# A change to a kernel

A Trainium2 kernel in raw Bass. Each change is traced through the code before it is run; then its result is given, and at the end why.

## The inputs

From the reference program:

~~~python
D_MODEL = 1024
BATCH = 1
SEQ = 256
DEPTH = 2
DEC_BATCH = 8
DEC_SEQ = 8
PAST_LEN = 2048
PAGE_SIZE = 128
PLE_DIM = 256
W_POOL = 512
POOL_WINDOWS = (2, 4, 8, 16)
N_POOL_GROUPS = 4
POOL_GROUP = W_POOL // N_POOL_GROUPS
POOL_BUF = max(POOL_WINDOWS) - 1
W_SCONV = 512
SCONV_K = 3
W_CCONV = 512
CCONV_K = 31
D_FF = 2816
N_BRANCH = 3
IN_COLS = W_POOL + 3 * W_SCONV + 2 * W_CCONV + N_BRANCH * D_MODEL
EPS = 1e-6
kernel_name = "hybrid_pool_shortconv_conformer_decoder_step"
~~~

The reference program's inputs, by name, type and shape:

~~~text
x_prompt: float32 [1, 256, 1024]
x_sample: float32 [8, 8, 1024]
p_prompt: float32 [2, 1, 256, 256]
p_sample: float32 [2, 8, 8, 256]
state_pool: float32 [2, 8, 15, 512]
state_sconv: float32 [2, 8, 2, 512]
state_cconv: float32 [2, 8, 30, 512]
g_f1_pre: float32 [2, 1024]
w_f1_gate: float32 [2, 1024, 2816]
w_f1_up: float32 [2, 1024, 2816]
w_f1_down: float32 [2, 2816, 1024]
g_f1_post: float32 [2, 1024]
g_mix_pre: float32 [2, 1024]
w_in: float32 [2, 1024, 6144]
pool_w: float32 [2, 4, 128, 128]
pool_scale: float32 [2, 512]
w_pool_out: float32 [2, 512, 1024]
sc_conv: float32 [2, 3, 512]
w_sc_out: float32 [2, 512, 1024]
cf_conv: float32 [2, 31, 512]
cf_conv_b: float32 [2, 512]
cf_ln_g: float32 [2, 512]
cf_ln_b: float32 [2, 512]
w_cf_out: float32 [2, 512, 1024]
w_o: float32 [2, 1024, 1024]
g_mix_post: float32 [2, 1024]
g_f2_pre: float32 [2, 1024]
w_f2_gate: float32 [2, 1024, 2816]
w_f2_up: float32 [2, 1024, 2816]
w_f2_down: float32 [2, 2816, 1024]
g_f2_post: float32 [2, 1024]
g_ple_pre: float32 [2, 1024]
w_ple_gate: float32 [2, 1024, 1024]
w_ple_proj: float32 [2, 256, 1024]
g_ple_post: float32 [2, 1024]
g_final: float32 [1024]
~~~

## The kernel

This version passes the check below. Parts that the changes do not touch are left out, as marked.

~~~python
from contextlib import ExitStack
import concourse.bass as bass
from concourse import mybir
F32 = mybir.dt.float32
F32R = mybir.dt.float32r
ALU = mybir.AluOpType
ACT = mybir.ActivationFunctionType
P = 128
DEPTH = 2
D = 1024
DFF = 2816
W = 512
PLE = 256
SEQ, NSEQ, SLEN = 256, 8, 8
T = SEQ + NSEQ * SLEN
TPAD = 384
DT, FT, WT, PT = D // P, DFF // P, W // P, PLE // P
EPS = 1e-6
CK, SK, WMAX = 31, 3, 16
CH, SH, AH = CK - 1, SK - 1, WMAX - 1
def padded(h):
    return h + SEQ + NSEQ * (h + SLEN)
PHASES = [("f1_up", FT // 2, DT), ("f1_dn", DT // 2, FT // 2),
# ... lines 24 to 28 left out
PAIRS = {n: p for n, p, _ in PHASES}
# ... lines 30 to 39 left out
_SQ = [("post1", DT), ("pre1", DT), ("ln", WT), ("post2", DT), ("pre2", DT),
       ("post3", DT), ("pre3", DT), ("post4", DT), ("pre4", DT)]
SQ0 = {n: sum(k for _, k in _SQ[:i]) for i, (n, _) in enumerate(_SQ)}
NSQ = sum(k for _, k in _SQ)
STAT = {n: i for i, (n, _) in enumerate(_SQ)}
NSTAT = len(_SQ)
X0 = {"b1": 0, "m": DT, "b2": 2 * DT, "b3": 3 * DT, "b4": 4 * DT}
NX = 5 * DT
# ... lines 48 to 56 left out
_COLS = [("g_f1_post", DT), ("g_mix_pre", DT), ("g_mix_post", DT), ("g_f2_pre", DT), ("g_f2_post", DT),
         ("g_ple_pre", DT), ("g_ple_post", DT), ("g_next", DT), ("pool_scale", WT), ("cf_conv_b", WT),
         ("cf_ln_g", WT), ("cf_ln_b", WT), ("sc_conv", SK * WT), ("cf_conv", CK * WT)]
COL = {n: sum(k for _, k in _COLS[:i]) for i, (n, _) in enumerate(_COLS)}
NCOL = sum(k for _, k in _COLS)
# ... lines 62 to 66 left out
def trunk(nc, x, par, side, early, streams, y, states):
    with ExitStack() as ctx:
        def sb(name, cols, dt=F32, where=ctx):
            return where.enter_context(nc.sbuf_tensor(name, [P, *cols], dt))
        def sem(name):
            return ctx.enter_context(nc.semaphore(name))
# ... lines 73 to 81 left out
        sg = sb("sg", [RING3, T])
        sq = sb("sq", [2, T])
# ... lines 84 to 86 left out
        cur = sb("cur", [NCOL])
# ... lines 88 to 99 left out
        with ExitStack() as ffn:
            mid_hi = sb("mid_hi", [FT, T], F32R, ffn)
            mid_lo = sb("mid_lo", [FT, T], F32R, ffn)
# ... lines 103 to 106 left out
        cc = sb("cc", [WT, T])
        y0_hi = sb("y0_hi", [WT, T], F32R)
        y0_lo = sb("y0_lo", [WT, T], F32R)
        y1_hi = sb("y1_hi", [WT, T], F32R)
        y1_lo = sb("y1_lo", [WT, T], F32R)
        gate = sb("gate", [DT, T])
        win = sb("win", [2, padded(AH)])
        pmf = sb("pmf", [T])
        ps = ctx.enter_context(nc.psum_tensor("ps", [P, 8, 512], F32))
        STATB = 7
        bc = ps[:, STATB, 64:64 + T]
        FIRST_BANKS = (4, 5, 6, 3)
        loaded = sem("loaded")
        raw_in = [sem("raw_in0"), sem("raw_in1")]
        early_in = sem("early_in")
        side_in = sem("side_in")
        const_ready = sem("const_ready")
        w_hi = sem("w_hi")
        w_lo = sem("w_lo")
# ... lines 126 to 131 stand in the diff
        rinv_ready = sem("rinv_ready")
        bc_full = sem("bc_full")
        rb_ready = sem("rb_ready")
# ... lines 135 to 138 left out
        x_ready = sem("x_ready")
        sig = sem("sig")
        swi = sem("swi")
        mid_ready = sem("mid_ready")
# ... lines 143 to 151 left out
        pw_hi_ready = sem("pw_hi_ready")
        poolw_done = sem("poolw_done")
# ... lines 154 to 167 stand in the diff
        y_ready = sem("y_ready")
        tick = sem("tick")
        block = ctx.enter_context(nc.Block())
        def v_half(L, ph, pair, j):
            return L * NHALF + 4 * (PAIR0[ph] + pair) + j + 1
# ... lines 173 to 181 stand in the diff
            return L * NSIG + SIG0[name] + m + 1
        def prompt(t):
# ... lines 184 to 190 left out
        def part(i, buf, hist_rows, tile, at):
            row = buf[:, tile, :]
            return pad_sample(row, hist_rows, at) if i else pad_prompt(row, hist_rows, at)
        def tok(i, row):
            return sample(row) if i else prompt(row)
# ... lines 196 to 210 stand in the diff
                sp.wait_ge(pw_split, L * 2 + 2)
                sp.dma_start(hist[:, 0:PT * T + WT * P], early[bass.ds(L, 1), :, :].rearrange("a p n -> (a p) n")).then_inc(early_in, 16)
                for ph, n, _ in PHASES:
                    if ph == "f1_dn":
                        sp.wait_ge(pw_split, L * 2 + 4)
# ... lines 216 to 226 stand in the diff
                whi, wlo = w_hi_sb[:, w, n:n + P], w_lo_sb[:, w, n:n + P]
                pe.matmul(out, whi, rhs_hi, start=start, stop=False, skip_group_check=True)
                pe.matmul(out, whi, rhs_lo, start=False, stop=False, skip_group_check=True)
# ... lines 230 to 251 stand in the diff
                        products(ps[:, FIRST_BANKS[j], 0:T], j, k * P, x_hi[:, k, :], x_lo[:, k, :], k == 0, False)
                for j in range(4):
                    for k in range(half, DT):
                        if j == 0:
# ... lines 256 to 295 stand in the diff
                    for c in range(2):
                        q = 2 * j + c
                        pe.wait_ge(moved, v_moved(L, ph, q) - 4)
                        for k in range(kt):
                            mm = products(ps[:, q % 4, 0:T], j, k * 2 * P + c * P, rhs_hi[:, k, :], rhs_lo[:, k, :],
# ... lines 301 to 317 stand in the diff
                pe.wait_ge(yb_ready, L * WT + WT)
                narrow(L, "out0", WT, y0_hi, y0_lo)
                pair_of_x(L, "gate1", 0, v_moved(L, "gate1", 0))
# ... lines 321 to 364 stand in the diff
                if j % 2 == 0:
                    act.wait_ge(raw_in[j // 2], (L * NPAIR + PAIR0[ph] + pair + 1) * 16)
                act.wait_ge(halves_done, v_half(L, ph, pair, j))
# ... lines 368 to 389 stand in the diff
                    act.activation(x_hi[:, m, :], h[:, m, :], ACT.Copy,
                                   scale=cur[:, COL[gain] + m:COL[gain] + m + 1]).then_inc(xhi_ready, 1)
                    square(h[:, m, :], L, name, m, m % 2)
# ... lines 393 to 401 stand in the diff
            def up_step(L, ph, nxt, pair, prev_pair):
                for j in range(4):
                    split(L, nxt, pair, j)
                    if j % 2 == 1:
# ... lines 406 to 415 stand in the diff
                up_step(L, up, dn, 0, PAIRS[up] - 1)
# ... lines 417 to 434 left out
            def gates(L, ph, group, name, m0, nxt, pair):
                for j in range(4):
                    split(L, nxt, pair, j)
# ... lines 438 to 458 stand in the diff
                act.wait_ge(par_ready, L + 1)
                ffn(L, "f1_up", "f1_dn", "glu", "post1", "g_f1_post")
                boundary(L, 0, "post1", "pre1", "g_mix_pre")
                for pair in range(2):
                    nxt = [("glu", 1), ("short", 0)][pair]
# ... lines 464 to 480 left out
                for j in range(4):
                    split(L, "gate1", 1, j)
                    sigmoid(gate[:, j, :], ga[:, j % 2, :], L, "gate1", j)
# ... lines 484 to 490 stand in the diff
                    sigmoid(gate[:, 4 + j, :], ga[:, j % 2, :], L, "gate1b", j)
                for j in range(4):
# ... lines 493 to 527 stand in the diff
                ffn(L, "f2_up", "f2_dn", "pg", "post3", "g_f2_post")
                boundary(L, 2, "post3", "pre3", "g_ple_pre")
                gates(L, "pg", "pg", "pg", 0, "pg", 1)
                for j in range(4):
                    split(L, "pp", 0, j)
                    sigmoid(gate[:, 4 + j, :], ga[:, j % 2, :], L, "pg", 4 + j)
# ... lines 534 to 541 stand in the diff
        @block.vector
        def _(dve):
            def split(L, ph, pair, j):
                dve.wait_ge(w_hi, v_half(L, ph, pair, j))
                n = HALF[ph]
# ... lines 547 to 565 stand in the diff
                            dve.wait_ge(h_ready, L * 4 * DT + n * DT + i - 1)
                        dve.tensor_tensor(ga[:, i % 2, :], f[:, i, :], bc, ALU.mult).then_inc(step_t, 1)
                    if i >= 2:
                        m = i - 2
                        dve.wait_ge(xhi_ready, v_x(L, b, m))
# ... lines 571 to 578 stand in the diff
                for j in range(4):
                    split(L, nxt, pair, j)
                    g = j // 2
                    dve.wait_ge(halves_done, v_half(L, ph, prev_pair, j) + 4)
                    if j % 2 == 0:
                        dve.wait_ge(mid_ready, L * 2 * FT + which * FT + 2 * prev_pair + g + 1)
# ... lines 585 to 593 stand in the diff
                    up_step(L, up, which, up, i, i - 1, range(4))
# ... lines 595 to 599 left out
            def gate_step(L, ph, group, pair, nxt, sname, m0, banks=range(4), taps=(), short=False):
                for j in range(4):
                    split(L, *nxt, j)
                    dve.wait_ge(halves_done, v_half(L, ph, pair, j) + 4)
                    dve.wait_ge(sig, v_sig(L, sname, m0 + j - 2))
                    move(ga[:, j % 2, :], banks[j])
                    if short:
                        short_gate(L, j)
                    if j < len(taps):
                        long_taps(L, taps[j])
# ... lines 610 to 625 left out
            def short_conv(L, t):
                dve.wait_ge(cv_ready, L * WT + t + 1)
                for k in range(SK):
                    c = COL["sc_conv"] + k * WT + t
                    for i in range(2):
                        src, dst = part(i, sbuf, SH, t, k), tok(i, f[:, t, :])
                        if k == 0:
                            dve.tensor_scalar(dst, src, cur[:, c:c + 1], None, ALU.mult).then_inc(c3, 1)
                        else:
                            dve.wait_ge(c3, L * NC3 + 2 * SK * t + 2 * (k - 1) + i + 1)
                            dve.scalar_tensor_tensor(dst, src, cur[:, c:c + 1], dst, ALU.mult, ALU.add).then_inc(c3, 1)
            def short_gate(L, t):
                dve.wait_ge(c3, L * NC3 + 2 * SK * (t + 1))
                dve.wait_ge(moved, v_moved(L, "bgate", t))
                dve.tensor_tensor(f[:, t, :], f[:, t, :], bg[:, t, :], ALU.mult).then_inc(c3, 1)
            dve.memset(ssq[:, T:TPAD], 0.0).then_inc(w_lo, 4)
            dve.memset(ones[:, :], 1.0).then_inc(moved, 4)
# ... lines 643 to 660 stand in the diff
                dve.wait_ge(par_ready, L + 1)
# ... lines 662 to 689 left out
                for j in range(4):
                    split(L, "gate1", 0, j)
                    dve.wait_ge(halves_done, v_half(L, "out0", 0, j) + 4)
                    for m in (2 * j, 2 * j + 1):
# ... lines 694 to 708 stand in the diff
                            n = (b - 1) * DT + m
                            if n >= 2:
                                dve.wait_ge(added, L * 2 * DT + n - 1)
                            dve.tensor_tensor(gb[:, m % 2, :], ps[:, m % 4, 0:T], gate[:, m, :], ALU.mult).then_inc(moved, 1)
# ... lines 713 to 718 stand in the diff
                add_branch(1, ("gate2", 0), False)
                dve.wait_ge(ln_mean, L + 1)
# ... lines 721 to 752 stand in the diff
                gate_step(L, "pg", "pg", 0, ("pg", 1), "pg", 0, banks=FIRST_BANKS)
                gate_step(L, "pg", "pg", 1, ("pp", 0), "pg", 4)
                for m in range(DT):
                    if m % 2 == 0:
                        dve.wait_ge(halves_done, v_half(L, "pp", 0, m // 2) + 4)
                    dve.wait_ge(sig, v_sig(L, "pg", m))
# ... lines 759 to 767 stand in the diff
        @block.gpsimd
        def _(pool):
            def wait_alone(s, value):
                pool.wait_ge(s, value)
                pool.sem_inc(tick, 1)
# ... lines 773 to 802 left out
            def pooling(L, g):
# ... lines 804 to 829 left out
                pool.tensor_copy(y1_hi[:, g, :], pmf[:, :]).then_inc(pstep, 1)
                s += 1
                pool.wait_ge(pstep, n + s)
                pool.tensor_tensor(y1_lo[:, g, :], pmf[:, :], y1_hi[:, g, :].bitcast(F32), ALU.subtract).then_inc(pm_ready, 1)
                pool.wait_ge(pm_ready, L * WT + g + 1)
            pool.memset(ident[:, :], 0.0).then_inc(const_ready, 1)
# ... lines 836 to 841 stand in the diff
                               pattern=[[-1, P]], channel_multiplier=1).then_inc(const_ready, 1)
            pool.wait_ge(const_ready, 5)
            pool.memset(gb[:, 0, :], 0.0).then_inc(const_ready, 1)
            with pool.Fori(0, DEPTH) as L:
# ... lines 846 to 896 left out
                def add_branch(b):
                    for m in range(DT):
# ... lines 899 to 901 left out
                        pool.tensor_tensor(f[:, m, :], f[:, m, :], gb[:, m % 2, :], ALU.add).then_inc(added, 1)
                for t in range(1, WT):
# ... lines 904 to 906 left out
                    else:
# ... lines 908 to 922 stand in the diff
                    hidden(L, "f2_up", 1, i)
# ... lines 924 to 933 left out
def _layout(i):
# ... lines 935 to 937 left out
    for n in ("1", "2"):
        g = _tiles(i[f"w_f{n}_gate"], DT, FT).swapaxes(1, 2)
# ... lines 940 to 945 stand in the diff
    pairs = lambda a, b: np.stack([a, b], 2).reshape(DEPTH, 2 * WT, DT, P, P)
    gate = lambda n: z[:, 6 * WT + n * DT:6 * WT + (n + 1) * DT]
# ... lines 948 to 954 left out
    st["wo"] = _slots(_tiles(i["w_o"], DT, DT).swapaxes(1, 2))
    st["pg"] = _slots(_tiles(i["w_ple_gate"], DT, DT).swapaxes(1, 2))
# ... lines 957 to 960 left out
    nxt = np.concatenate([i["g_f1_pre"][1:], i["g_final"][None]])
    blocks = []
    for l in range(DEPTH):
        src = dict({n: i[n][l] for n, _ in _COLS if n != "g_next"}, g_next=nxt[l])
# ... lines 965 to 971 left out
    par = np.concatenate(blocks, 1)
# ... lines 973 to 1010 left out
~~~

## The check

Each version is built for the chip and then run in the instruction-level simulator with its race detector on. The run must end, and the outputs must be finite and agree with the reference within bounds. A version can fail by a data race, a semaphore race, a deadlock, NaN or inf, wrong values, a read of memory that it has not written, or a refusal by the build. The simulator fills memory that was never written with NaN and refuses most reads of bytes that still belong to an earlier tile. The race detector takes semaphore waits and drains, with what follows from them, as order. Queue order serves between TensorE's matmuls and transposes, except in the row-tile case below; on another engine it does not order a compute instruction's write after an earlier compute instruction's read, whatever the distance. It also counts as data races, when nothing orders them, two engines on one PSUM bank and 32-partition quadrant, reads included; two matmuls from different row tiles of one tiling mode into one bank and quadrant; and two Pool instructions in which different Q7 cores both read or both write the same 16 partitions, the cores being counted from each operand's start partition. A wait on an engine's compute instruction covers its earlier compute instructions. Most reads of SBUF or PSUM bytes last written under another tensor's name are refused, padding included.

## Change 1, to the kernel above

~~~diff
--- before.py
+++ after.py
@@ -126,6 +126,7 @@
         halves_done = sem("halves_done")
         moved = sem("moved")
         squared = sem("squared")
+        f_out = sem("f_out")
         summed = sem("summed")
         stat_full = sem("stat_full")
         root_ready = sem("root_ready")
@@ -154,14 +155,17 @@
         ya_hi = sem("ya_hi")
         yb_ready = sem("yb_ready")
         yb_step = sem("yb_step")
-        yc_ready = sem("yc_ready")
+        silu_even = sem("silu_even")
+        silu_odd = sem("silu_odd")
+        yc_hi = sem("yc_hi")
+        yc_even = sem("yc_even")
+        yc_odd = sem("yc_odd")
         added = sem("added")
         ln_sum = sem("ln_sum")
         ln_mean = sem("ln_mean")
         ln_step = sem("ln_step")
         ln_sig = sem("ln_sig")
         ln_y = sem("ln_y")
-        yc_step = sem("yc_step")
         hist_in = sem("hist_in")
         staged = sem("staged")
         stored = sem("stored")
@@ -173,9 +177,11 @@
         def v_moved(L, ph, n):
             return L * NMOVED + MOVED0[ph] + n + 5
         def v_sq(L, name, m):
-            return DT + L * NSQ + SQ0[name] + m + 1
+            return L * NSQ + (m + 1 if name is None else DT + SQ0[name] + m + 1)
+        def v_f(L, n, m):
+            return (L * 4 + n) * DT + m + 3
         def v_stat(L, name):
-            return L * NSTAT + STAT[name] + 2
+            return L * NSTAT + (1 if name is None else STAT[name] + 2)
         def v_x(L, b, m):
             return DT + L * NX + X0[b] + m + 1
         def v_sig(L, name, m):
@@ -196,15 +202,18 @@
         @block.sync
         def _(sp):
             sp.dma_start(pars[:, :], par).then_inc(loaded, 16)
-            sp.dma_start(h[:, :, :], x.rearrange("p (k t) -> p k t", t=T)).then_inc(loaded, 16)
-            def load_pair(L, ph, pair):
+            for c in range(2):
+                k = slice(c * (DT // 2), (c + 1) * (DT // 2))
+                sp.dma_start(h[:, k, :], x.rearrange("p (k t) -> p k t", t=T)[:, k, :]).then_inc(loaded, 16)
+            def load_pair(L, ph, pair, layer=None):
                 src = streams[ph]
                 for s in range(2):
                     sp.wait_ge(w_lo, L * NHALF + 4 * (PAIR0[ph] + pair) + 2 * s + 2)
-                    row = (L * PAIRS[ph] + pair) * 2 + s
+                    row = ((L if layer is None else layer) * PAIRS[ph] + pair) * 2 + s
                     sp.dma_start(raw[:, 2 * s:2 * s + 2, 0:HALF[ph]],
                                  src[bass.ds(row, 1), :, :].rearrange("a p (h n) -> (a p) h n", h=2)
                                  ).then_inc(raw_in[s], 16)
+            load_pair(0, "f1_up", 0)
             with sp.Fori(0, DEPTH) as L:
                 sp.wait_ge(stored, L * 16 + 16)
                 sp.sem_inc(tick, 1)
@@ -216,11 +225,12 @@
                         sp.dma_start(hist[:, 0:sum(HISTORY)],
                                      side[bass.ds(L, 1), :, :].rearrange("a p n -> (a p) n")).then_inc(side_in, 16)
                     if n > 2:
-                        with sp.Fori(0, n) as i:
+                        with sp.Fori(1 if ph == "f1_up" else 0, n) as i:
                             load_pair(L, ph, i)
                     else:
                         for i in range(n):
                             load_pair(L, ph, i)
+                load_pair(L + 1, "f1_up", 0, layer=DEPTH - 1)
         @block.tensor
         def _(pe):
             def products(out, w, n, rhs_hi, rhs_lo, start, stop):
@@ -230,22 +240,26 @@
                 return pe.matmul(out, wlo, rhs_hi, start=False, stop=stop, skip_group_check=True)
             def wait_half(L, ph, pair, j):
                 pe.wait_ge(w_lo, v_half(L, ph, pair, j) + 4)
-            def pair_of_x(L, ph, pair, moved0, between={}, stat=None):
+            def pair_of_x(L, ph, pair, moved0, between={}, stat=None, banks_free=False, last=None, xl=None):
                 for j in range(4):
                     wait_half(L, ph, pair, j)
-                    if moved0 is not None:
+                    if j < 3 and banks_free:
+                        pass
+                    elif j == 3 and last is not None:
+                        pe.wait_ge(moved, last)
+                    else:
                         pe.wait_ge(moved, moved0 + j - 4)
                     for k in range(DT):
+                        if xl is not None and j == 0:
+                            pe.wait_ge(x_ready, xl + k + 1)
                         mm = products(ps[:, j, 0:T], j, k * P, x_hi[:, k, :], x_lo[:, k, :], k == 0, k == DT - 1)
                     mm.then_inc(halves_done, 1)
                     if j in between:
                         between[j](L, stat)
-            def first_pair(L, ph, xname, xl, moved0, stat=None):
+            def first_pair(L, ph, xl, stat):
                 half = DT // 2
                 for j in range(4):
                     wait_half(L, ph, 0, j)
-                if moved0 is not None:
-                    pe.wait_ge(moved, moved0 - 1)
                 for k in range(half):
                     pe.wait_ge(x_ready, xl + k + 1)
                     for j in range(4):
@@ -256,40 +270,36 @@
                             pe.wait_ge(x_ready, xl + k + 1)
                         mm = products(ps[:, FIRST_BANKS[j], 0:T], j, k * P, x_hi[:, k, :], x_lo[:, k, :], False, k == DT - 1)
                     mm.then_inc(halves_done, 1)
-                    if j == 1 and stat is not None:
-                        sums(*stat)
-                    if j == 2 and stat is not None:
-                        spread(*stat)
+                    if j == 1:
+                        sums(L, stat)
+                    if j == 2:
+                        spread(L, stat)
             def sums(L, name):
-                if name is None:
-                    pe.wait_ge(summed, DT)
-                    v = 1
-                else:
-                    n = WT if name == "ln" else DT
-                    pe.wait_ge(summed, v_sq(L, name, n - 1))
+                n = WT if name == "ln" else DT
+                pe.wait_ge(summed, v_sq(L, name, n - 1))
                 for t in range(3):
                     mm = pe.matmul(ps[:, STATB, t:t + 1], ssq[:, t * P:(t + 1) * P], ones[:, 0:1], start=True, stop=True)
                 mm.then_inc(stat_full, 1)
             def spread(L, name):
-                pe.wait_ge(rinv_ready, 1 if name is None else v_stat(L, name))
+                pe.wait_ge(rinv_ready, v_stat(L, name))
                 for t in range(3):
                     n = min(P, T - t * P)
                     mm = pe.matmul(ps[:, STATB, 64 + t * P:64 + t * P + n], rinv[:, t:t + 1].broadcast_to([P, P]),
                                    ident[:, 0:n], start=True, stop=True)
                 mm.then_inc(bc_full, 1)
-            def down(L, ph, which, moved_all, sq):
+            def down(L, ph, up, which, n):
                 with pe.Fori(0, PAIRS[ph]) as i:
-                    pe.wait_ge(moved, moved_all)
-                    for g in range(2):
-                        pe.wait_ge(squared, v_sq(L, sq, 2 * i + g - 2))
-                        for c in range(2):
-                            j = 2 * g + c
-                            wait_half(L, ph, i, j)
-                            pe.wait_ge(mid_ready, L * 2 * FT + which * FT + 2 + (c + 1) * (FT // 2))
-                            for k in range(FT // 2):
-                                m = c * (FT // 2) + k
-                                mm = products(ps[:, g, 0:T], j, k * P, mid_hi[:, m, :], mid_lo[:, m, :], m == 0, m == FT - 1)
-                            mm.then_inc(halves_done, 1)
+                    pe.wait_ge(moved, v_moved(L, up, 4 * PAIRS[up] - 3))
+                    for j in range(4):
+                        g, c = j % 2, j // 2
+                        wait_half(L, ph, i, j)
+                        if c == 0:
+                            pe.wait_ge(f_out, v_f(L, n, 2 * i + g - 2))
+                        pe.wait_ge(mid_ready, L * 2 * FT + which * FT + 2 + (c + 1) * (FT // 2))
+                        for k in range(FT // 2):
+                            m = c * (FT // 2) + k
+                            mm = products(ps[:, g, 0:T], j, k * P, mid_hi[:, m, :], mid_lo[:, m, :], m == 0, m == FT - 1)
+                        mm.then_inc(halves_done, 1)
             def narrow(L, ph, kt, rhs_hi, rhs_lo):
                 for j in range(4):
                     wait_half(L, ph, 0, j)
@@ -301,17 +311,16 @@
                                           k == 0, k == kt - 1)
                     mm.then_inc(halves_done, 1)
             pe.wait_ge(const_ready, 6)
-            sums(0, None)
-            spread(0, None)
             with pe.Fori(0, DEPTH) as L:
-                first_pair(L, "f1_up", "b4", L * NX, v_moved(L, "f1_up", 0))
-                with pe.Fori(1, PAIRS["f1_up"]) as i:
+                first_pair(L, "f1_up", L * NX, None)
+                pair_of_x(L, "f1_up", 1, v_moved(L, "f1_up", 4), banks_free=True)
+                with pe.Fori(2, PAIRS["f1_up"]) as i:
                     pair_of_x(L, "f1_up", i, v_moved(L, "f1_up", 4 * i))
-                down(L, "f1_dn", 0, v_moved(L, "f1_up", 4 * PAIRS["f1_up"] - 1), "post1")
+                down(L, "f1_dn", "f1_up", 0, 0)
                 sums(L, "post1")
                 spread(L, "post1")
-                first_pair(L, "glu", "b1", v_x(L, "b1", -1), None, (L, "pre1"))
-                pair_of_x(L, "glu", 1, v_moved(L, "glu", 4))
+                first_pair(L, "glu", v_x(L, "b1", -1), "pre1")
+                pair_of_x(L, "glu", 1, v_moved(L, "glu", 4), banks_free=True)
                 for ph in ("short", "pool", "bgate", "gate0"):
                     for i in range(PAIRS[ph]):
                         pair_of_x(L, ph, i, v_moved(L, ph, 4 * i))
@@ -321,44 +330,47 @@
                 pe.wait_ge(pw_split, L * 2 + 4)
                 for g in range(WT):
                     pe.wait_ge(pm_ready, L * WT + g + 1)
-                    pe.wait_ge(moved, v_moved(L, "poolw", g) - 4)
+                    if g == 3:
+                        pe.wait_ge(moved, v_moved(L, "gate1", 3))
+                    out = ps[:, FIRST_BANKS[g], 0:T]
                     whi, wlo = pw_hi[:, g * P:(g + 1) * P], pw_lo[:, g * P:(g + 1) * P]
-                    pe.matmul(ps[:, g, 0:T], whi, y1_hi[:, g, :], start=True, stop=False)
-                    pe.matmul(ps[:, g, 0:T], whi, y1_lo[:, g, :], start=False, stop=False)
-                    pe.matmul(ps[:, g, 0:T], wlo, y1_hi[:, g, :], start=False, stop=True).then_inc(poolw_done, 1)
-                pair_of_x(L, "gate1", 1, v_moved(L, "gate1b", 0))
+                    pe.matmul(out, whi, y1_hi[:, g, :], start=True, stop=False)
+                    pe.matmul(out, whi, y1_lo[:, g, :], start=False, stop=False)
+                    pe.matmul(out, wlo, y1_hi[:, g, :], start=False, stop=True).then_inc(poolw_done, 1)
+                pair_of_x(L, "gate1", 1, v_moved(L, "gate1", 4), last=v_moved(L, "poolw", 3))
                 pe.wait_ge(moved, v_moved(L, "poolw", WT - 1))
                 narrow(L, "out1", WT, y0_hi, y0_lo)
                 pe.wait_ge(ln_sum, L * (WT - 1) + WT - 1)
                 pe.matmul(bc, meanw[:, :], pmf[:, :], start=True, stop=True).then_inc(ln_mean, 1)
-                pair_of_x(L, "gate2", 0, v_moved(L, "gate2", 0))
-                pair_of_x(L, "gate2", 1, v_moved(L, "gate2", 4), {0: sums, 1: spread}, "ln")
-                pe.wait_ge(yc_ready, L * WT + WT)
+                pair_of_x(L, "gate2", 0, v_moved(L, "gate2", 0), {2: sums, 3: spread}, "ln")
+                pair_of_x(L, "gate2", 1, v_moved(L, "gate2", 4))
+                pe.wait_ge(yc_even, L * 2 + 2)
+                pe.wait_ge(yc_odd, L * 2 + 2)
                 narrow(L, "out2", WT, y1_hi, y1_lo)
-                first_pair(L, "wo", "m", v_x(L, "m", -1), v_moved(L, "out2", 8))
+                pair_of_x(L, "wo", 0, v_moved(L, "out2", 8), xl=v_x(L, "m", -1))
                 for j in range(4):
                     wait_half(L, "wo", 1, j)
-                    if j == 3:
-                        pe.wait_ge(squared, v_sq(L, "post2", 3))
+                    pe.wait_ge(f_out, v_f(L, 1, j))
                     for k in range(DT):
                         mm = products(ps[:, j, 0:T], j, k * P, x_hi[:, k, :], x_lo[:, k, :], k == 0, k == DT - 1)
                     mm.then_inc(halves_done, 1)
                 sums(L, "post2")
                 spread(L, "post2")
-                first_pair(L, "f2_up", "b2", v_x(L, "b2", -1), None, (L, "pre2"))
-                with pe.Fori(1, PAIRS["f2_up"]) as i:
+                first_pair(L, "f2_up", v_x(L, "b2", -1), "pre2")
+                pair_of_x(L, "f2_up", 1, v_moved(L, "f2_up", 4), banks_free=True)
+                with pe.Fori(2, PAIRS["f2_up"]) as i:
                     pair_of_x(L, "f2_up", i, v_moved(L, "f2_up", 4 * i))
-                down(L, "f2_dn", 1, v_moved(L, "f2_up", 4 * PAIRS["f2_up"] - 1), "post3")
+                down(L, "f2_dn", "f2_up", 1, 2)
                 sums(L, "post3")
                 spread(L, "post3")
-                first_pair(L, "pg", "b3", v_x(L, "b3", -1), None, (L, "pre3"))
-                pair_of_x(L, "pg", 1, v_moved(L, "pg", 4))
+                first_pair(L, "pg", v_x(L, "b3", -1), "pre3")
+                pair_of_x(L, "pg", 1, v_moved(L, "pg", 4), banks_free=True)
                 narrow(L, "pp", PT, p_hi[:, :].rearrange("p (k t) -> p k t", t=T),
                        p_lo[:, :].rearrange("p (k t) -> p k t", t=T))
                 sums(L, "post4")
                 spread(L, "post4")
-                sums(L, "pre4")
-                spread(L, "pre4")
+            sums(DEPTH, None)
+            spread(DEPTH, None)
         @block.scalar
         def _(act):
             def split(L, ph, pair, j):
@@ -368,22 +380,22 @@
                 n = HALF[ph]
                 act.activation(w_hi_sb[:, j, 0:n], raw[:, j, 0:n], ACT.Copy).then_inc(w_hi, 1)
             def square(src, L, name, m, par):
-                act.wait_ge(summed, v_sq(L, name, m - 2) if name else m - 1)
+                act.wait_ge(summed, v_sq(L, name, m - 2))
                 act.activation(sq[:, par, :], src, ACT.Square).then_inc(squared, 1)
             def finish_root(L, name):
-                act.wait_ge(stat_full, 1 if name is None else v_stat(L, name))
+                act.wait_ge(stat_full, v_stat(L, name))
                 twice = 4.0 if name in ("post1", "post3") else 1.0
                 width = W if name == "ln" else D
                 e = eps[:, 1:2] if twice == 4.0 else eps[:, 0:1]
                 act.activation(root[:, :], ps[:, STATB, 0:3], ACT.Sqrt, bias=e, scale=twice / width).then_inc(root_ready, 1)
             def keep_rb(L, name):
-                act.wait_ge(bc_full, 1 if name is None else v_stat(L, name))
+                act.wait_ge(bc_full, v_stat(L, name))
                 act.activation(rb[:, :], bc, ACT.Copy).then_inc(rb_ready, 1)
-            def out_of_psum(src, L, name, m, par, gain):
+            def output(src, L, name, m, par, gain):
+                square(src, L, name, m, par)
                 act.activation(f[:, bass.ds(m, 1), :] if not isinstance(m, int) else f[:, m, :], src, ACT.Copy,
                                scale=cur[:, bass.ds(COL[gain] + m, 1)] if not isinstance(m, int)
-                               else cur[:, COL[gain] + m:COL[gain] + m + 1])
-                square(src, L, name, m, par)
+                               else cur[:, COL[gain] + m:COL[gain] + m + 1]).then_inc(f_out, 1)
             def chase(L, b, gain, name, n):
                 for m in range(DT):
                     act.wait_ge(h_ready, L * 4 * DT + n * DT + m + 1)
@@ -393,9 +405,10 @@
             def boundary(L, n, post, pre, gain):
                 finish_root(L, post)
                 chase(L, None, gain, pre, n)
-                finish_root(L, pre)
-                act.preload_act_table(ACT.Sigmoid)
-                keep_rb(L, pre)
+                if n < 3:
+                    finish_root(L, pre)
+                    act.preload_act_table(ACT.Sigmoid)
+                    keep_rb(L, pre)
             def sigmoid(out, src, L, ph, n):
                 act.wait_ge(moved, v_moved(L, ph, n))
                 act.activation(out, src, ACT.Sigmoid).then_inc(sig, 1)
@@ -406,10 +419,10 @@
                         sigmoid(sg[:, j // 2, :], ga[:, j // 2, :], L, ph, 4 * prev_pair + j - 1)
             def down_step(L, ph, nxt, pair, prev_pair, name, gain):
                 for j in range(4):
+                    if j >= 2:
+                        act.wait_ge(halves_done, v_half(L, ph, prev_pair, j) + 4)
+                        output(ps[:, j % 2, 0:T], L, name, 2 * prev_pair + j % 2, j % 2, gain)
                     split(L, nxt, pair, j)
-                    if j % 2 == 1:
-                        act.wait_ge(halves_done, v_half(L, ph, prev_pair, j) + 4)
-                        out_of_psum(ps[:, j // 2, 0:T], L, name, 2 * prev_pair + j // 2, j // 2, gain)
             def ffn(L, up, dn, after, name, gain):
                 with act.Fori(1, PAIRS[up]) as i:
                     up_step(L, up, up, i, i - 1)
@@ -438,21 +451,21 @@
                     sigmoid(gate[:, m0 + j, :], ga[:, j % 2, :], L, group, j)
                     if ph != "pg":
                         product3(L)
-            act.wait_ge(loaded, 32)
             act.wait_ge(const_ready, 6)
             act.preload_act_table(ACT.Sqrt)
             for m in range(DT):
+                act.wait_ge(loaded, 32 if m < DT // 2 else 48)
                 act.activation(x_hi[:, m, :], h[:, m, :], ACT.Copy,
                                scale=pars[:, FIRST_G + m:FIRST_G + m + 1]).then_inc(xhi_ready, 1)
                 if m >= 2:
                     act.wait_ge(summed, m - 1)
                 act.activation(sq[:, m % 2, :], h[:, m, :], ACT.Square).then_inc(squared, 1)
-            finish_root(0, None)
-            keep_rb(0, None)
-            act.preload_act_table(ACT.Sigmoid)
+            for j in range(4):
+                split(0, "f1_up", 0, j)
             with act.Fori(0, DEPTH) as L:
-                for j in range(4):
-                    split(L, "f1_up", 0, j)
+                finish_root(L, None)
+                act.preload_act_table(ACT.Sigmoid)
+                keep_rb(L, None)
                 act.wait_ge(early_in, L * 16 + 16)
                 act.activation(p_hi[:, :], p_raw, ACT.Copy).then_inc(pw_hi_ready, 1)
                 act.activation(pw_hi[:, :], pw_raw, ACT.Copy).then_inc(pw_hi_ready, 1)
@@ -484,7 +497,7 @@
                     product3(L)
                 for g in range(WT):
                     act.wait_ge(poolw_done, L * WT + g + 1)
-                    act.activation(y0_hi[:, g, :], ps[:, g, 0:T], ACT.Copy,
+                    act.activation(y0_hi[:, g, :], ps[:, FIRST_BANKS[g], 0:T], ACT.Copy,
                                    scale=cur[:, COL["pool_scale"] + g:COL["pool_scale"] + g + 1]).then_inc(ya_hi, 1)
                 for j in range(4):
                     split(L, "out1", 0, j)
@@ -493,35 +506,39 @@
                     split(L, "gate2", 0, j)
                 for j in range(4):
                     split(L, "gate2", 1, j)
-                    act.wait_ge(ln_step, L * 3 * WT + j + 1)
-                    square(cc[:, j, :], L, "ln", j, j % 2)
+                    if j < 2:
+                        for t in (2 * j, 2 * j + 1):
+                            act.wait_ge(ln_step, L * 3 * WT + t + 1)
+                            square(cc[:, t, :], L, "ln", t, t % 2)
                     sigmoid(gate[:, j, :], ga[:, j % 2, :], L, "gate2", j)
-                act.preload_act_table(ACT.Sqrt)
-                finish_root(L, "ln")
-                act.preload_act_table(ACT.Sigmoid)
+                    if j == 2:
+                        act.preload_act_table(ACT.Sqrt)
+                        finish_root(L, "ln")
+                        act.preload_act_table(ACT.Sigmoid)
+                for t in range(WT):
+                    act.wait_ge(ln_step, L * 3 * WT + WT + t + 1)
+                    act.activation(sg[:, t, :], cc[:, t, :], ACT.Sigmoid,
+                                   scale=cur[:, COL["cf_ln_g"] + t:COL["cf_ln_g"] + t + 1],
+                                   bias=cur[:, COL["cf_ln_b"] + t:COL["cf_ln_b"] + t + 1]).then_inc(ln_sig, 1)
                 for j in range(4):
                     split(L, "out2", 0, j)
-                    act.wait_ge(ln_step, L * 3 * WT + WT + j + 1)
-                    if j >= 2:
-                        act.wait_ge(yc_ready, L * WT + j - 1)
-                    act.activation(sg[:, j % 2, :], cc[:, j, :], ACT.Sigmoid,
-                                   scale=cur[:, COL["cf_ln_g"] + j:COL["cf_ln_g"] + j + 1],
-                                   bias=cur[:, COL["cf_ln_b"] + j:COL["cf_ln_b"] + j + 1]).then_inc(ln_sig, 1)
                     sigmoid(gate[:, 4 + j, :], ga[:, j % 2, :], L, "gate2", 4 + j)
-                for j in range(4):
-                    split(L, "wo", 0, j)
+                    if j < 2:
+                        for t in (j, j + 2):
+                            act.wait_ge((silu_even, silu_odd)[j], L * 2 + t // 2 + 1)
+                            act.activation(y1_hi[:, t, :], cc[:, t, :], ACT.Copy).then_inc(yc_hi, 1)
+                for j in range(4):
                     for m in (2 * j, 2 * j + 1):
+                        if m % 2:
+                            split(L, "wo", 0, j)
                         act.wait_ge(added, L * 2 * DT + DT + m + 1)
                         act.activation(x_hi[:, m, :], f[:, m, :], ACT.Copy).then_inc(xhi_ready, 1)
                 act.preload_act_table(ACT.Sqrt)
-                for j in range(4):
-                    split(L, "wo", 1, j)
-                    act.wait_ge(halves_done, v_half(L, "wo", 0, j) + 4)
-                    out_of_psum(ps[:, FIRST_BANKS[j], 0:T], L, "post2", j, j % 2, "g_mix_post")
-                for j in range(4):
-                    split(L, "f2_up", 0, j)
-                    act.wait_ge(halves_done, v_half(L, "wo", 1, j) + 4)
-                    out_of_psum(ps[:, j, 0:T], L, "post2", 4 + j, j % 2, "g_mix_post")
+                for pair, nxt in ((0, ("wo", 1)), (1, ("f2_up", 0))):
+                    for j in range(4):
+                        act.wait_ge(halves_done, v_half(L, "wo", pair, j) + 4)
+                        output(ps[:, j, 0:T], L, "post2", 4 * pair + j, j % 2, "g_mix_post")
+                        split(L, *nxt, j)
                 boundary(L, 1, "post2", "pre2", "g_f2_pre")
                 act.wait_ge(staged, L * 6 + 6)
                 act.dma_start(states[bass.ds(L, 1), :, :].rearrange("a p n -> (a p) n"), hist[:, :]).then_inc(stored, 16)
@@ -534,8 +551,12 @@
                 act.preload_act_table(ACT.Sqrt)
                 for m in range(DT):
                     act.wait_ge(moved, v_moved(L, "pp", m))
-                    out_of_psum(gate[:, m, :], L, "post4", m, m % 2, "g_ple_post")
+                    output(gate[:, m, :], L, "post4", m, m % 2, "g_ple_post")
+                    if m % 2:
+                        split(L + 1, "f1_up", 0, m // 2)
                 boundary(L, 3, "post4", "pre4", "g_next")
+            finish_root(DEPTH, None)
+            keep_rb(DEPTH, None)
             act.wait_ge(y_ready, DT)
             act.dma_start(y, f[:, :, :].rearrange("p k t -> p (k t)")).then_inc(stored, 16)
             act.wait_ge(stored, 16 * DEPTH + 32)
@@ -547,19 +568,20 @@
                 dve.tensor_tensor(w_lo_sb[:, j, 0:n], raw[:, j, 0:n], w_hi_sb[:, j, 0:n].bitcast(F32),
                                   ALU.subtract).then_inc(w_lo, 1)
             def add_square(L, name, m, par):
-                dve.wait_ge(squared, v_sq(L, name, m) if name else m + 1)
+                dve.wait_ge(squared, v_sq(L, name, m))
                 first = isinstance(m, int) and m == 0
                 if first:
                     dve.tensor_copy(ssq[:, 0:T], sq[:, par, :]).then_inc(summed, 1)
                 else:
-                    dve.wait_ge(summed, v_sq(L, name, m - 1) if name else m)
+                    dve.wait_ge(summed, v_sq(L, name, m - 1))
                     dve.tensor_tensor(ssq[:, 0:T], ssq[:, 0:T], sq[:, par, :], ALU.add).then_inc(summed, 1)
             def invert(L, name):
-                dve.wait_ge(root_ready, 1 if name is None else v_stat(L, name))
+                dve.wait_ge(root_ready, v_stat(L, name))
                 dve.reciprocal(rinv[:, :], root[:, :]).then_inc(rinv_ready, 1)
             def boundary(L, n, b, post, pre, gain):
                 invert(L, post)
                 dve.wait_ge(bc_full, v_stat(L, post))
+                dve.wait_ge(f_out, v_f(L, n, DT - 1))
                 for i in range(DT + 2):
                     if i < DT:
                         if i >= 2:
@@ -571,8 +593,9 @@
                         dve.scalar_tensor_tensor(x_lo[:, m, :], h[:, m, :], cur[:, COL[gain] + m:COL[gain] + m + 1],
                                                  x_hi[:, m, :].bitcast(F32), ALU.mult, ALU.subtract).then_inc(x_ready, 1)
                         add_square(L, pre, m, m % 2)
-                invert(L, pre)
-                dve.wait_ge(rb_ready, L * 4 + n + 2)
+                if n < 3:
+                    invert(L, pre)
+                    dve.wait_ge(rb_ready, L * 4 + n + 2)
             def move(out, bank):
                 dve.tensor_tensor(out, ps[:, bank, 0:T], rb[:, :], ALU.mult).then_inc(moved, 1)
             def up_step(L, ph, which, nxt, pair, prev_pair, banks):
@@ -585,9 +608,9 @@
                     move((ga, gb)[j % 2][:, g, :], banks[j])
             def down_step(L, nxt, pair, prev_pair, name, peel=False):
                 for j in range(4):
+                    if j >= 2:
+                        add_square(L, name, 2 * prev_pair + j % 2, j % 2)
                     split(L, nxt, pair, j)
-                    if j % 2 == 1:
-                        add_square(L, name, 2 * prev_pair + j // 2, j // 2)
             def ffn(L, up, dn, after, which, name):
                 up_step(L, up, which, up, 1, 0, FIRST_BANKS)
                 with dve.Fori(2, PAIRS[up]) as i:
@@ -643,18 +666,18 @@
             dve.memset(meanw[:, :], 1.0 / W).then_inc(const_ready, 1)
             dve.memset(eps[:, 0:1], EPS).then_inc(const_ready, 1)
             dve.memset(eps[:, 1:2], 4 * EPS).then_inc(const_ready, 1)
-            dve.wait_ge(loaded, 32)
             for m in range(DT):
+                dve.wait_ge(loaded, 32 if m < DT // 2 else 48)
                 dve.wait_ge(xhi_ready, m + 1)
                 dve.scalar_tensor_tensor(x_lo[:, m, :], h[:, m, :], pars[:, FIRST_G + m:FIRST_G + m + 1],
                                          x_hi[:, m, :].bitcast(F32), ALU.mult, ALU.subtract).then_inc(x_ready, 1)
                 add_square(0, None, m, m % 2)
-            invert(0, None)
+            for j in range(4):
+                split(0, "f1_up", 0, j)
             with dve.Fori(0, DEPTH) as L:
                 dve.tensor_copy(cur[:, :], pars[:, bass.ds(L * NCOL, NCOL)]).then_inc(par_ready, 1)
+                invert(L, None)
                 dve.wait_ge(rb_ready, L * 4 + 1)
-                for j in range(4):
-                    split(L, "f1_up", 0, j)
                 dve.wait_ge(pw_hi_ready, L * 2 + 2)
                 dve.tensor_tensor(p_lo[:, :], p_raw, p_hi[:, :].bitcast(F32), ALU.subtract).then_inc(pw_split, 1)
                 dve.tensor_tensor(pw_lo[:, :], pw_raw, pw_hi[:, :].bitcast(F32), ALU.subtract).then_inc(pw_split, 1)
@@ -694,15 +717,14 @@
                         dve.wait_ge(sig, v_sig(L, "gate0", m))
                         dve.tensor_tensor(f[:, m, :], ps[:, m % 4, 0:T], gate[:, m, :], ALU.mult).then_inc(moved, 1)
                     long_taps(L, 2)
-                gate_step(L, "gate1", "gate1", 0, ("gate1", 1), "gate1", 0, taps=(3, 3, 3, 3))
+                gate_step(L, "gate1", "gate1", 0, ("gate1", 1), "gate1", 0, taps=(3, 3, 2, 1))
                 for g in range(WT):
                     dve.wait_ge(ya_hi, L * WT + g + 1)
-                    dve.scalar_tensor_tensor(y0_lo[:, g, :], ps[:, g, 0:T], cur[:, COL["pool_scale"] + g:COL["pool_scale"] + g + 1],
+                    dve.scalar_tensor_tensor(y0_lo[:, g, :], ps[:, FIRST_BANKS[g], 0:T], cur[:, COL["pool_scale"] + g:COL["pool_scale"] + g + 1],
                                              y0_hi[:, g, :].bitcast(F32), ALU.mult, ALU.subtract).then_inc(moved, 1)
-                gate_step(L, "gate1", "gate1b", 1, ("out1", 0), "gate1", 4, taps=(3, 3))
+                gate_step(L, "gate1", "gate1b", 1, ("out1", 0), "gate1", 4, taps=(2, 3, 2, 2))
                 def add_branch(b, nxt, xlo):
                     for j in range(4):
-                        split(L, *nxt, j)
                         dve.wait_ge(halves_done, v_half(L, f"out{b}", 0, j) + 4)
                         for m in (2 * j, 2 * j + 1):
                             dve.wait_ge(sig, v_sig(L, f"gate{b}", m))
@@ -713,6 +735,7 @@
                         if xlo and j:
                             x_of_sum(2 * j - 2)
                             x_of_sum(2 * j - 1)
+                        split(L, *nxt, j)
                 def x_of_sum(m):
                     dve.wait_ge(xhi_ready, v_x(L, "m", m))
                     dve.tensor_tensor(x_lo[:, m, :], f[:, m, :], x_hi[:, m, :].bitcast(F32), ALU.subtract).then_inc(x_ready, 1)
@@ -721,32 +744,41 @@
                 for t in range(WT):
                     dve.tensor_tensor(cc[:, t, :], cc[:, t, :], bc, ALU.subtract).then_inc(ln_step, 1)
                 for j in range(4):
+                    if j == 3:
+                        invert(L, "ln")
                     split(L, "gate2", 1, j)
                     dve.wait_ge(halves_done, v_half(L, "gate2", 0, j) + 4)
                     dve.wait_ge(sig, v_sig(L, "gate2", j - 2))
                     move(ga[:, j % 2, :], j)
-                    add_square(L, "ln", j, j % 2)
-                invert(L, "ln")
+                    if j < 2:
+                        add_square(L, "ln", 2 * j, 0)
+                        add_square(L, "ln", 2 * j + 1, 1)
                 dve.wait_ge(bc_full, v_stat(L, "ln"))
                 for t in range(WT):
                     dve.tensor_tensor(cc[:, t, :], cc[:, t, :], bc, ALU.mult).then_inc(ln_step, 1)
+                for t in range(WT):
+                    dve.wait_ge(ln_sig, L * WT + t + 1)
+                    g, b = COL["cf_ln_g"] + t, COL["cf_ln_b"] + t
+                    dve.tensor_scalar(cc[:, t, :], cc[:, t, :], cur[:, g:g + 1], cur[:, b:b + 1], ALU.mult, ALU.add).then_inc(ln_step, 1)
+                for t in (0, 2):
+                    dve.wait_ge(ln_step, L * 3 * WT + 2 * WT + t + 1)
+                    dve.tensor_tensor(cc[:, t, :], cc[:, t, :], sg[:, t, :], ALU.mult).then_inc(silu_even, 1)
                 for j in range(4):
                     split(L, "out2", 0, j)
-                    dve.wait_ge(ln_sig, L * WT + j + 1)
-                    g, b = COL["cf_ln_g"] + j, COL["cf_ln_b"] + j
-                    dve.tensor_scalar(cc[:, j, :], cc[:, j, :], cur[:, g:g + 1], cur[:, b:b + 1], ALU.mult, ALU.add).then_inc(ln_step, 1)
                     dve.wait_ge(halves_done, v_half(L, "gate2", 1, j) + 4)
                     dve.wait_ge(sig, v_sig(L, "gate2", 4 + j - 2))
                     move(ga[:, j % 2, :], j)
+                    if j == 0:
+                        for t in (0, 2):
+                            dve.wait_ge(yc_hi, L * WT + t // 2 + 1)
+                            dve.tensor_tensor(y1_lo[:, t, :], cc[:, t, :], y1_hi[:, t, :].bitcast(F32), ALU.subtract).then_inc(yc_even, 1)
                 add_branch(2, ("wo", 0), True)
                 x_of_sum(DT - 2)
                 x_of_sum(DT - 1)
-                for j in range(4):
-                    split(L, "wo", 1, j)
-                    add_square(L, "post2", j, j % 2)
-                for j in range(4):
-                    split(L, "f2_up", 0, j)
-                    add_square(L, "post2", 4 + j, j % 2)
+                for pair, nxt in ((0, ("wo", 1)), (1, ("f2_up", 0))):
+                    for j in range(4):
+                        add_square(L, "post2", 4 * pair + j, j % 2)
+                        split(L, *nxt, j)
                 boundary(L, 1, "b2", "post2", "pre2", "g_f2_pre")
                 ffn(L, "f2_up", "f2_dn", "pg", 1, "post3")
                 boundary(L, 2, "b3", "post3", "pre3", "g_ple_pre")
@@ -759,9 +791,14 @@
                     dve.tensor_tensor(gate[:, m, :], ps[:, m % 4, 0:T], gate[:, m, :], ALU.mult).then_inc(moved, 1)
                     if m >= 2:
                         add_square(L, "post4", m - 2, m % 2)
+                    if m % 2 == 1 and m > 1:
+                        split(L + 1, "f1_up", 0, m // 2 - 1)
                 for m in (DT - 2, DT - 1):
                     add_square(L, "post4", m, m % 2)
+                split(L + 1, "f1_up", 0, 3)
                 boundary(L, 3, "b4", "post4", "pre4", "g_next")
+            invert(DEPTH, None)
+            dve.wait_ge(rb_ready, DEPTH * 4 + 1)
             for m in range(DT):
                 c = COL["g_next"] + m
                 dve.scalar_tensor_tensor(f[:, m, :], h[:, m, :], cur[:, c:c + 1], rb[:, :], ALU.mult, ALU.mult).then_inc(y_ready, 1)
@@ -836,6 +873,7 @@
             pool.memset(ga[:, 0, :], 0.0).then_inc(mid_ready, 2)
             pool.memset(ga[:, 1, :], 0.0).then_inc(halves_done, 4)
             pool.memset(gb[:, 1, :], 0.0).then_inc(stored, 16)
+            pool.memset(sg[:, 1, :], 0.0).then_inc(f_out, 2)
             pool.memset(sg[:, 0, :], 0.0).then_inc(pw_split, 2)
             pool.wait_ge(const_ready, 4)
             pool.affine_select(out=ident[:, :], in_=ident[:, :], compare_op=ALU.not_equal, fill=1.0, base=0,
@@ -908,15 +946,12 @@
                         pool.wait_ge(ln_sum, L * (WT - 1) + t - 1)
                     pool.tensor_tensor(pmf[:, :], cc[:, 0, :] if t == 1 else pmf[:, :], cc[:, t, :], ALU.add).then_inc(ln_sum, 1)
                 add_branch(1)
-                for t in range(WT):
-                    n = L * WT * 2 + 2 * t
+                for t in (1, 3):
                     pool.wait_ge(ln_step, L * 3 * WT + 2 * WT + t + 1)
-                    pool.tensor_tensor(pmf[:, :], cc[:, t, :], sg[:, t % 2, :], ALU.mult).then_inc(yc_step, 1)
-                    wait_alone(yc_step, n + 1)
-                    pool.tensor_copy(y1_hi[:, t, :], pmf[:, :]).then_inc(yc_step, 1)
-                    pool.wait_ge(yc_step, n + 2)
-                    pool.tensor_tensor(y1_lo[:, t, :], pmf[:, :], y1_hi[:, t, :].bitcast(F32), ALU.subtract).then_inc(yc_ready, 1)
-                    pool.wait_ge(yc_ready, L * WT + t + 1)
+                    pool.tensor_tensor(cc[:, t, :], cc[:, t, :], sg[:, t, :], ALU.mult).then_inc(silu_odd, 1)
+                for t in (1, 3):
+                    pool.wait_ge(yc_hi, L * WT + 2 + t // 2 + 1)
+                    pool.tensor_tensor(y1_lo[:, t, :], cc[:, t, :], y1_hi[:, t, :].bitcast(F32), ALU.subtract).then_inc(yc_odd, 1)
                 add_branch(2)
                 update_h(L, 1)
                 with pool.Fori(0, PAIRS["f2_up"]) as i:
@@ -940,6 +975,7 @@
         u = _tiles(i[f"w_f{n}_up"], DT, FT).swapaxes(1, 2)
         st[f"f{n}_up"] = _slots(np.stack([g, u], 2).reshape(DEPTH, 2 * FT, DT, P, P))
         d = _tiles(i[f"w_f{n}_down"], FT, DT).swapaxes(1, 2)
+        d = d.reshape(DEPTH, DT // 2, 2, 2, FT // 2, P, P).swapaxes(2, 3)
         st[f"f{n}_dn"] = _slots(d.reshape(DEPTH, 2 * DT, FT // 2, P, P))
     z = _tiles(i["w_in"], DT, 6 * WT + 3 * DT).swapaxes(1, 2)
     blk = lambda n: z[:, n * WT:(n + 1) * WT]
~~~

### Trace

1. Hunks in order.
- Semaphores: adds `f_out`, `silu_even`, `silu_odd`, `yc_hi`, `yc_even`, `yc_odd`; drops `yc_ready`, `yc_step`.
- `v_sq`, `v_stat` accept None at any layer; `v_f` is new.
- SP: `h` loads in two DMAs; f1_up pair 0 is loaded before the loop and again at each layer's end.
- PE: `banks_free`, `last` and `xl` are added; `first_pair` loses its `moved` wait and always runs sums/spread; `down` reorders to g=j%2, c=j//2; poolw moves to banks 4,5,6,3; the ln sums move.
- ACT: `output` squares first and increments `f_out`; the pre4 root moves to the next layer's start; the ln and silu work is reordered.
- DVE: boundary 3 skips `invert` and the `rb_ready` wait; `invert(L, None)` follows the `cur` copy; the silu even tiles move here.
- Pool: memset of `sg[:, 1]`; silu odd tiles in place.
- `_layout`: f_dn halves are swapped.

2. Counts under None. `v_sq(L,"pre4",m)` = 8 + L·NSQ + (NSQ−8) + m+1 = (L+1)·NSQ + m+1, which equals `v_sq(L+1,None,m)`. `v_stat(L,"pre4")` = 9L+8+2 = 9L+10, and `v_stat(L+1,None)` = 9(L+1)+1 = 9L+10. `v_x(L,"b4",m)` = 8+40L+32+m+1 = (L+1)·40+m+1, matching `xl = L*NX`. `rb_ready` rises four per layer: None, pre1, pre2, pre3. The waits are L·4+1 and L·4+n+2, then 9 at the end. All agree.

3. Weight stream. The pre-loop `load_pair(0,"f1_up",0)` needs w_lo 2 and 4, which the `ssq` memset's increment of 4 gives. At L=0 the closing load uses `layer=DEPTH-1`, so layer 1's pair 0. At L=1 it loads the same rows again, in bounds, and the last splits consume them. SP's inner loop starts at 1. No count is skipped.

4. `down`. Does j=2 hold group 0's end? g=0 for j=0,2 and g=1 for j=1,3, so ACT's `if j >= 2` with bank j%2 reads finished groups. The layout swap makes slot j = 2c+g. With f_out starting at 2, i=0 waits for (4L+n)·8+1 and +2, and i=1 waits for `v_f(L,n,0)` before reusing bank 0. `output` increments after both reads of the bank, so PE cannot meet them. c=0 waits for 13 mid tiles' worth of count and c=1 for 24, as FT//2 = 11. Banks 0 and 1 are free through `v_moved(up, 4P-3)`, the last pair's j=1.

5. Banks without `moved` waits. After `first_pair` on 4,5,6,3, `banks_free` writes 0..2. For glu their earlier readers (ACT outputs, the last up moves) precede `dve.wait_ge(f_out, v_f(L, n, DT - 1))`, which precedes the x_ready values PE waited for. j=3 waits for `v_moved(...,4)-1`, the move of bank 3. poolw in bank 3 waits for `v_moved(L,"gate1",3)`, and gate1 pair 1 j=3 waits for poolw 3. wo pair 0 waits for out2 4+j, and wo pair 1 for `v_f(L,1,j)`. These close.

6. Layer norm, as a possible deadlock. The squares are all added at DVE's j=0,1, which need gate2 pair 0 halves 0 and 1. PE then does j=2 and sums. ACT's root comes after its j=2 sigmoid, which needs only move 2, and DVE's `invert` comes before its j=3 split. PE's j=3 matmuls precede `spread` and need a w_lo of pair 0, long done. No cycle exists.

7. Silu. ACT's yc_hi order is tiles 0,2,1,3; DVE waits for 1,2 and Pool for 3,4. DVE's y1_lo at j=0 follows its own move 4, which ACT's sigmoid needs first, so ACT reaches the tile-0 copy. The tiles of `cc` and `sg` are disjoint between DVE and Pool. `sg[:, t]` with t=3 needs RING3 at least 4; that line is left out. Tap counts: 9+9 against 12+6, both 18.

8. wo. ACT's split of slot j waits only for the even tile's sum before it; DVE's split of slot j comes after both moves. DVE's x_of_sum for tiles 0,1 comes at j=1. PE's j=0 waits tile by tile. This finishes.

9. Waits that went with the removed block. Boundary 3 formerly ended with `invert(L, pre)` and `dve.wait_ge(rb_ready, ...)`. The root count came from ACT after `stat_full`, which PE raised after `summed` reached tile 7. So DVE had a wait covering its own earlier instructions before the next trip. What now stands between the end of trip 0 and the start of trip 1 on DVE?

The last trip of the boundary loop, i=9, m=7, is:
- `dve.wait_ge(xhi_ready, v_x(L, b, m))`, raised by ACT;
- `dve.scalar_tensor_tensor(x_lo[:, m, :], h[:, m, :], cur[:, COL[gain] + m:COL[gain] + m + 1], ...)`, which reads column g_next+7 of `cur`;
- in `add_square`, waits for `squared` of tile 7 and `summed` of tile 6, then the add.

`if n < 3:` skips the rest. Trip 1 opens with `dve.tensor_copy(cur[:, :], pars[:, bass.ds(L * NCOL, NCOL)])`, which writes every column of `cur`. Only afterwards does `invert(L, None)` wait for root_ready.

10. Does any wait cover the tile-7 x_lo read? `summed` at tile 6 covers DVE up to the tile-6 add, issued before x_lo of tile 7. `squared` at tile 7 comes from ACT, whose square waited for `summed` of tile 5 only. `xhi_ready` of tile 7 precedes the read. x_ready of tile 7 is awaited by PE, but nothing flows from PE back to DVE before the copy. The split of slot 3 is issued before the boundary. So the write of `cur` follows an earlier DVE read with queue order alone. By the check, on engines other than TensorE queue order does not order a write after an earlier read. The Trainium skill's VectorE page likewise warns that the DRAIN is not a data fence, there for a read after a write.

11. Could the loop edge order it? `dve.Fori` shows no drain or wait in the printed lines. ACT's reads of `cur` are covered by xhi_ready and f_out; only DVE's own read is open. Trip 0's copy has no such reader, since the preamble reads `pars`. The overlap is therefore met at the start of trip 1, on every schedule.

12. Weighing. The counts, banks and reordered groups close. The uncovered pair is the x_lo read of `cur` for tile 7 in layer 0's boundary 3 and layer 1's copy into `cur`; the moved `invert` took its order away. Values would probably stay right, but the detector should report the pair as a write after an unordered read. RING3 is the only lesser doubt. The forecast is a data race on `cur`.

Verdict before the run: it fails with a data race (chance of passing: 10 in 100).

### Result

The version failed with a semaphore race.

~~~text
SemaphoreRace: Activation (I-4211) waits for semaphore $100 loaded >= 32, which can be met by SP (I-52) (incremented it to 16), SP (I-53) (incremented it to 32) and also by SP (I-53) (incremented it to 32), SP (I-54) (incremented it to 48): on hardware the wait may pass after either.
~~~

## Trying a fix

Activation (I-4211) waits for `loaded` >= 32 in the preamble. SP's I-52, I-53 and I-54 fit the `pars` load and the two halves of `h`, each adding 16. The change split the `h` load, so the count now ends at 48. Nothing orders the three completions for this wait, so by the report 32 may be the first two or the last two, and the wait does not show that `pars` has landed. The DVE preamble has the same wait. The early half has to keep its own full count, so the second half needs a semaphore of its own; raising the waits to 48 would give up the split. Separately, steps 9 and 10 hold: DVE's copy into `cur` has no wait covering tile 7's `x_lo` read, so it needs the `summed` count.

~~~diff
--- before.py
+++ after.py
@@ -118,4 +118,5 @@
         FIRST_BANKS = (4, 5, 6, 3)
         loaded = sem("loaded")
+        h_tail = sem("h_tail")
         raw_in = [sem("raw_in0"), sem("raw_in1")]
         early_in = sem("early_in")
@@ -205,5 +206,5 @@
             for c in range(2):
                 k = slice(c * (DT // 2), (c + 1) * (DT // 2))
-                sp.dma_start(h[:, k, :], x.rearrange("p (k t) -> p k t", t=T)[:, k, :]).then_inc(loaded, 16)
+                sp.dma_start(h[:, k, :], x.rearrange("p (k t) -> p k t", t=T)[:, k, :]).then_inc((loaded, h_tail)[c], 16)
             def load_pair(L, ph, pair, layer=None):
                 src = streams[ph]
@@ -455,5 +456,5 @@
             act.preload_act_table(ACT.Sqrt)
             for m in range(DT):
-                act.wait_ge(loaded, 32 if m < DT // 2 else 48)
+                act.wait_ge(loaded if m < DT // 2 else h_tail, 32 if m < DT // 2 else 16)
                 act.activation(x_hi[:, m, :], h[:, m, :], ACT.Copy,
                                scale=pars[:, FIRST_G + m:FIRST_G + m + 1]).then_inc(xhi_ready, 1)
@@ -668,5 +669,5 @@
             dve.memset(eps[:, 1:2], 4 * EPS).then_inc(const_ready, 1)
             for m in range(DT):
-                dve.wait_ge(loaded, 32 if m < DT // 2 else 48)
+                dve.wait_ge(loaded if m < DT // 2 else h_tail, 32 if m < DT // 2 else 16)
                 dve.wait_ge(xhi_ready, m + 1)
                 dve.scalar_tensor_tensor(x_lo[:, m, :], h[:, m, :], pars[:, FIRST_G + m:FIRST_G + m + 1],
@@ -676,4 +677,5 @@
                 split(0, "f1_up", 0, j)
             with dve.Fori(0, DEPTH) as L:
+                dve.wait_ge(summed, v_sq(L, None, DT - 1))
                 dve.tensor_copy(cur[:, :], pars[:, bass.ds(L * NCOL, NCOL)]).then_inc(par_ready, 1)
                 invert(L, None)
~~~

`loaded` now totals 32 and `h_tail` 16, so each wait asks for all that its semaphore can receive and no subset meets it. `summed` reaches 8 before trip 0 and NSQ + 8 before trip 1, both by adds already issued, so the new wait cannot deadlock and it covers the tile 7 read. The risk is a further race among the many reordered groups, or in left-out lines, that this early stop hid; one more semaphore should fit. Chance of passing: 77 in 100.

The patched version passed the check.

The pass confirms that a full count on each semaphore removes the ambiguity, and that the waits reach their counts; the patched version was not run on a chip. The patch cures the reported fault and keeps the split load of `h`. Its `summed` wait closes the `cur` pair by the check's rules, but no run showed that race or tested the line alone. It gives up a copy into `cur` that starts before tile 7's add is done.

## Why change 1 failed

The deciding rule stands in the Trainium skill's page on DMA: completion is not FIFO per issuing engine, and two in-flight DMAs on one semaphore can fill each other's count. Before the change two DMAs raised `loaded` and the waits asked for their whole total. A chip would be exposed too: that page records partitions reading stale on trn2 under a shared semaphore. Harm in this kernel was not run.

The trace in hindsight. No step visited the place. Step 1 records "`h` loads in two DMAs" and no later step returns to it. Step 3 takes SP's weight stream only, and the changed line `act.wait_ge(loaded, 32 if m < DT // 2 else 48)` is never quoted. Three increments of 16 against a wait for 32 show the fault in the printed diff, and step 12's "The counts, banks and reordered groups close" was too broad. Its "RING3 is the only lesser doubt" left the `loaded` waits out as well.

Steps 9 to 11 named another fault: layer 1's copy into `cur` after an unordered read for tile 7. By the check's stated rule it likely stands in the failing version, but the run reported the semaphore race and did not show it. In the patched version `dve.wait_ge(summed, v_sq(L, None, DT - 1))` asks at L=1 for NSQ + 8 = 76, which equals `v_sq(0, "pre4", 7)`, the add issued after that read.

Step 4 also misspoke: 13 and 24 are counts that include a starting 2, so they stand for 11 and 22 mid tiles.

To carry over. When a DMA is split and its pieces keep one semaphore, look at each increment that a wait does not count. It is safe when it is ordered after that wait, or after the increments that the wait counted; where it is ordered after neither, as here, the wait does not say which of the DMAs landed.
